# A change to a kernel

A Trainium2 kernel in raw Bass. Each change is traced through the code before it is run; then its result is given, and at the end why.

## The inputs

From the reference program:

~~~python
D_MODEL = 1024
BATCH = 1
SEQ = 256
DEPTH = 1
N_HEADS = 8
HEAD_DIM = 64
ATTN_WIDTH = N_HEADS * HEAD_DIM
MOBA_BLOCK = 256
MOBA_TOPK = 3
MOBA_Q_CHUNK = 64
POOL_WINDOWS = (2, 4, 8, 16)
POOL_GROUPS = len(POOL_WINDOWS)
POOL_WIDTH = D_MODEL // 2
POOL_GROUP_WIDTH = POOL_WIDTH // POOL_GROUPS
N_BRANCHES = 2
IN_WIDTH = 3 * ATTN_WIDTH + POOL_WIDTH + N_BRANCHES * D_MODEL
REL_BUCKETS = 32
REL_MAX_DIST = 128
N_EXPERT_GROUPS = 4
EXPERTS_PER_GROUP = 8
N_EXPERTS = N_EXPERT_GROUPS * EXPERTS_PER_GROUP
EXPERT_TOPK = 2
D_EXPERT = D_MODEL // 2
N_MOD = 6
EPS = 1e-6
NEG_INF = -1e30
DEPTH_2 = 2
HGRN_WIDTH = D_MODEL // 4
HGRN_HEADS = HGRN_WIDTH // HEAD_DIM
HGRN_CHUNK = 64
FOURIER_WIDTH = D_MODEL // 4
FOURIER_GROUPS = FOURIER_WIDTH // HEAD_DIM
ATTN_WIDTH_2 = D_MODEL // 2
ATTN_HEADS = ATTN_WIDTH_2 // HEAD_DIM
MIX_WIDTH = HGRN_WIDTH + FOURIER_WIDTH + ATTN_WIDTH_2
DILATED_PATTERNS = ((128, 1), (512, 4), (2048, 16))
ROPE_THETA = 10000.0
D_FF = 4 * D_MODEL
def setup_inputs(seed=0):
    out = dict(first_inputs(seed))
    for name, value in second_inputs(seed + 1).items():
        if name != "x":
            out[name + "_2"] = value
    return out
def setup_inputs(seed=0):
    import zlib
    import numpy as np
    out = dict(_drawn_inputs(seed))
    spreads = {}
    factors = {'norm1_g': 3.507,
     'b_gate': 8.0,
     'rel_bias': 2.692,
     'b_router_group': 8.0,
     'b_router_expert': 6.841,
     'attn_norm_w_2': 3.903,
     'hgrn_lower_bounds_2': 4.699,
     'final_norm_w_2': 2.698}
    for name, (base, spread) in spreads.items():
        noise = np.random.default_rng([zlib.crc32(name.encode()), seed]).standard_normal(out[name].shape)
        drawn = base * np.exp(spread * noise) if base else spread * noise
        out[name] = jnp.asarray(drawn.astype(out[name].dtype))
    for name, factor in factors.items():
        out[name] = (out[name] * factor).astype(out[name].dtype)
    return out
~~~

## The kernel

This version passes the check below. Parts that the changes do not touch are left out, as marked.

~~~python
import concourse.bass as bass
import concourse.mybir as mybir
import numpy as np
from concourse.alu_op_type import AluOpType as ALU
F32 = mybir.dt.float32
I32 = mybir.dt.int32
ACT = mybir.ActivationFunctionType
AX = mybir.AxisListType
P = 128
D = 1024
S = 256
KC = D // P
# ... lines 13 to 88 left out
    m[:, 1, NM - 1] = (r // BLOCK == t // BLOCK) & (r >= t)
    put("hmask", m)
    a = np.zeros((4, S, S))
    for g, w in enumerate(WINDOWS):
        for t in pos:
            lo = max(t + 1 - w, 0)
            a[g, lo:t + 1, t] = 1.0 / (t + 1 - lo)
            a[g, t, t] -= 1.0
    put("pool_a", a.reshape(4, ST, P, S).transpose(2, 0, 1, 3))
    return c
def slot_constants():
    row = np.arange(P)
    tri = (row[:, None] < row[None]).astype(np.float32)
    slots = np.arange(1, SLOTS + 1, dtype=np.float32)
    return np.concatenate([tri, np.broadcast_to(slots, (P, SLOTS))], 1)
def bias_table():
    m = np.arange(NB_ROW)
    n = np.maximum(m - (P - 1), 0)
    nf = np.maximum(n, 1).astype(np.float32)
    big = 16 + (np.log(nf / np.float32(16)) / np.float32(np.log(8.0)) * np.float32(16)).astype(np.int32)
    b = np.where(n < 16, n, np.minimum(big, BUCKETS - 1))
    t = np.zeros((BUCKETS + 1, NB_ROW), np.float32)
    past = m >= P - 1
    t[b[past], m[past]] = 1.0
    t[BUCKETS, ~past] = NEG
    return t
T_EXP = T_ADA + T_IN + T_BRANCH + T_OUT
T_LAYERS = T_EXP + NE * T_EXPERT
# ... lines 117 to 123 stand in the diff
    for t in range(N_TILES):
        n = t % R if t < T_EXP else (t - T_EXP) % (R + RX) if t < T_LAYERS else (t - T_LAYERS) % RL
        slot.append(n)
        use.append(uses.get(n, 0))
        before.append(last.get(n, -1))
        uses[n], last[n] = use[-1] + 1, t
    return slot, use, before
SLOT, USE, BEFORE = slots()
SEMS = ("x_in prm_in prm_late ones_set cst_in late_in tab_in pos_in pool_in row_out bias_in mask_in slots_in result_out slots_freed ada_freed "
        "cact_ready cact_spread ada_rows ada_acc squares sq_added recip root h_scaled h_shifted trig_ready rope_ready lb_diff lb_exp lb_step "
        "dve_step shift_routed rms_ready route_exp_in route_exp_out picked most_known x_moe xw x_out "
        "row_max row_exp prob mixed1 "
        "mix_half o_half col_a col_b pick_ready pickw_ready gathered x_dve gy_act gy_dve "
        "silu_done act_ready act_turned a_copied put_turned put_ready last_scattered "
        "over_ready over_filled over_diag over_cb over_cbs over_gate over_up over_silu over_mul over_a over_done over_h "
        "sig_ready forget log_in log_f keys cum_ready "
        "ex_in ex_out decay pair_half_0 pair_half_1 far_out at_ready at_sum placed o_square o_scaled hg_ready q_turned k_turned rot_b rot_a rot_ready folded "
        "last_recip last_root h_last score_max score_exp prob_ready hid_ready relu_done first_product sum_ready sum_used diff_ready x_down two_added").split()
class Count:
    def __init__(self, sem):
        self.sem, self.n = sem, 0
    def up(self, ins):
        ins.then_inc(self.sem, 1)
        self.n += 1
        return ins
class Use:
    def __init__(self, n, use, ap):
        self.n, self.use, self.ap = n, use, ap
class G:
    def __init__(self, nc, ctx, dram, out):
        self.nc, self.dram, self.out = nc, dram, out
        sem = lambda n: ctx.enter_context(nc.semaphore(n))
        self.s = {n: sem(n) for n in SEMS}
        self.slot_filled = [sem(f"slot_filled_{i}") for i in range(R + RX)]
        self.bank_full = [sem(f"bank_full_{i}") for i in range(8)]
        self.bank_free = [sem(f"bank_free_{i}") for i in range(8)]
        self.step = Count(self.s["dve_step"])
# ... lines 161 to 164 left out
        self.owed = 0
# ... lines 166 to 197 left out
    def take(self, e, key, n=None):
# ... lines 199 to 201 left out
        u = self.at[key] = Use(n, self.fills[n], self.bank[n][:, :])
# ... lines 203 to 208 left out
    def full(self, e, *key):
        u = self.at[key]
        e.wait_ge(self.bank_full[u.n], u.use + 1)
        return u.ap
    def read(self, key, ins):
        return ins.then_inc(self.bank_free[self.at[key].n], 1)
    def evac(self, e, *key):
        u = self.at[key]
        e.wait_ge(self.bank_free[u.n], u.use + 1)
    def last(self, u, ins):
        return ins.then_inc(self.bank_full[u.n], 1)
    def filled(self, e, t):
        e.wait_ge(self.slot_filled[SLOT[t]], 16 * (USE[t] + 1))
        return self.ring[SLOT[t]]
    def hand_back(self, ins):
        if self.owed:
            ins.then_inc(self.s["slots_freed"], 1)
            self.owed -= 1
        return ins
    def after(self, e):
        if self.step.n:
            e.wait_ge(self.step.sem, self.step.n)
# ... lines 231 to 233 left out
        self.add, self.causal, self.out, self.pbuf, self.ptbuf = add, causal, out, pbuf, ptbuf
# ... lines 235 to 239 left out
def memory(g):
# ... lines 241 to 267 left out
    g.sq = g.gate[:, 0:KC * S].rearrange("p (k t) -> p k t", k=KC)
# ... lines 269 to 298 left out
    g.sq2 = g.chunks("sq2", 8)
    g.rs2, g.scr2 = g.area("rs2", S)[:, :], g.area("scr2", S)[:, :]
# ... lines 301 to 306 left out
    g.xw = g.m_all[:, 0:KC * S].rearrange("p (k t) -> p k t", k=KC)
# ... lines 308 to 311 left out
    near = g.sq2.rearrange("p h t -> p (h t)")
# ... lines 313 to 320 left out
    g.hid = g.chunks("hid", 32)
    g.sums = [g.ring[RL + n] for n in range(2)]
    g.cq_turned, g.ck_turned = (g.ring[RL][:, n * 4 * S:(n + 1) * 4 * S].rearrange("p (c t) -> p c t", c=4) for n in range(2))
    near_cols = g.sq2.rearrange("p h t -> p (h t)")
    apart = lambda a, n: a[:, n * 512:(n + 1) * 512].rearrange("p (k t) -> p k t", k=4)
    g.h_diff = [apart(near_cols, n) for n in range(3)]
    rest = [apart(a, n) for a in (g.ring[RL + 2], g.ring[RL + 3], g.m_all[:, KC * S:2 * KC * S]) for n in range(4)]
    g.hid_diff = [rest[3 * b:3 * b + 3] for b in range(4)]
    g.pair_a, g.pair_c = g.AL[:, 0:256], g.AL[:, 256:768]
    g.t1_last = apart(near_cols, 3)
# ... lines 331 to 353 left out
def layer_tile(l, j):
    return T_LAYERS + l * T_LAYER + j
# ... lines 356 to 363 left out
    if old in ADA_TILES:
        sp.wait_ge(g.s["ada_freed"], ADA_TILES.index(old) + 1)
    elif old < T_EXP:
        sp.wait_ge(g.s["slots_freed"], OTHER_TILES.index(old) + 1)
    elif T_EXP <= old < T_LAYERS:
        n = old - T_EXP
        sp.wait_ge(g.s["col_b" if n % 2 else "col_a"], n // 2 + 1)
    else:
        sp.wait_ge(g.s["slots_freed"], len(OTHER_TILES) + old - T_LAYERS + 1)
def sp_program(sp, g):
    w = g.dram["weights"]
    sp.dma_start(g.x_t[:, :], g.dram["x"]).then_inc(g.s["x_in"], 16)
    for t in range(T_LAYERS):
        slot_free(sp, g, t)
        sp.dma_start(g.ring[SLOT[t]][:, :], w[t]).then_inc(g.slot_filled[SLOT[t]], 16)
    sp.wait_ge(g.s["most_known"], 1)
    most = sp.value_load(g.most[0:1, 0:1])
    with sp.If(most > CAP):
        with sp.Fori(0, PAIRS) as i:
            for ex in range(2):
                sp.wait_ge(g.s["over_done"], i * 2 + (ex + 1))
                for n in range(T_EXPERT):
                    t = T_EXP + 4 * (n // 2) + 2 * (n % 2) + ex
                    sp.dma_start(g.ring[n][:, :], w[bass.ds(i * 12 + t, 1)].rearrange("a p f -> (a p) f")).then_inc(g.s["over_filled"], 16)
        sp.wait_ge(g.s["over_done"], NE + 1)
    for t in range(T_LAYERS, N_TILES):
        slot_free(sp, g, t)
# ... lines 391 to 400 stand in the diff
    for k in range(last + 1):
        ins = e.matmul(u.ap[:, 0:S], g.c("ones"), sq[:, k, :], start=k == 0, stop=k == last)
    g.last(u, ins)
def pe_norm_last(e, g):
    u = g.take(e, ("ss", 6))
    for k in (0, KC - 2, KC - 1):
        if k == 0:
            e.wait_ge(g.s["sq_added"], ADDED[6])
        else:
            e.wait_ge(g.s["squares"], SQUARES[6] + k + 1)
        ins = e.matmul(u.ap[:, 0:S], g.c("ones"), g.sq2[:, k, :], start=k == 0, stop=k == KC - 1)
    g.last(u, ins)
def pe_norm_two(e, g):
    u = g.take(e, ("ss", 2))
    for n, sq in enumerate((g.sq2, g.sq3)):
        e.wait_ge(g.s["two_added"], n + 1)
# ... lines 417 to 423 stand in the diff
        ready(k)
        ins = e.matmul(u.ap[:, 0:S], w[:, k * width + j * P:k * width + (j + 1) * P], acts[:, k, :], start=k == 0, stop=k == kc - 1)
        if k < kc - 1:
            g.hand_back(ins)
    g.last(u, ins)
def pe_tokens(e, g, key, w, acts, ready):
    for tt in range(ST):
        u = g.take(e, (*key, tt))
        for k in range(KC):
            ready(k)
            ins = e.matmul(u.ap[:, 0:256], acts[:, k, tt * P:(tt + 1) * P], w[:, k * 256:(k + 1) * 256], start=k == 0, stop=k == KC - 1)
            if k < KC - 1:
                g.hand_back(ins)
        g.last(u, ins)
def pe_scores(e, g, A, c):
    for qt in range(ST):
        for j in range(2):
            lo, nk = DH * j, A.keys(qt)
            u = g.take(e, (A.name, "s", c, j, qt))
            A.qk_ready(e, c)
            g.last(u, e.matmul(u.ap[:, 0:nk], A.q[lo:lo + DH, c, qt * P:(qt + 1) * P], A.k[lo:lo + DH, c, 0:nk], start=True, stop=True))
def pe_turn(e, g, A, c):
    for j in range(2):
        u = g.take(e, (A.name, "t", c, j))
        e.wait_ge(g.s["prob"], A.base + 4 * c + 2 * j + 2)
        for n, (kt, qt) in enumerate(A.pieces()):
            pr = A.pbuf[(4 * c + 2 * j + qt) % 8]
# ... lines 451 to 473 left out
def pe_ada_rows(e, g, i):
    w = g.filled(e, ada_tile(FRONT[i]))
# ... lines 476 to 496 left out
def pe_unread(e, g, n):
    e.wait_ge(g.s["ones_set"], 1)
    twice = g.c("ones").unsqueeze(1).to_broadcast([P, 2, P])
    for i in range(n):
        e.matmul(g.bank[5][:, 0:S].rearrange("p (n t) -> p n t", n=2), g.c("ones"), twice, start=True, stop=True)
def pe_first(e, g, A):
# ... lines 503 to 505 left out
    def part(j, ks):
        w = g.filled(e, in_tile(j))
        for jj in range(2):
            if ks[0] == 0:
                qk[j, jj] = g.take(e, ("qk", 2 * j + jj))
            u = qk[j, jj]
            for k in ks:
                h_ready(e, g, 0, k)
                ins = e.matmul(u.ap[:, 0:S], w[:, k * 256 + jj * P:k * 256 + (jj + 1) * P], g.h[:, k, :], start=k == 0, stop=k == KC - 1)
                if k < KC - 1 and (k, jj) != (ks[0], 0):
# ... lines 516 to 518 left out
        if ks[-1] == KC - 1:
            g.owed += 1
# ... lines 521 to 527 left out
    pe_norm_added(e, g, 0)
# ... lines 529 to 556 left out
    for j in range(4):
        w = g.filled(e, in_tile(4 + j))
        pe_tokens(e, g, ("vu", j), w, g.h, ready)
        g.owed += 1
# ... lines 561 to 565 left out
    for j in range(8):
        w = g.filled(e, in_tile(8 + j))
        for jj in range(2):
            pe_chunk(e, g, ("gate", 2 * j + jj), w, jj, 256, KC, g.h, ready)
        g.owed += 1
# ... lines 571 to 588 left out
    for j in range(2):
        w = g.filled(e, branch_tile(j))
        for jj in range(4):
            pe_chunk(e, g, ("attn", 4 * j + jj), w, jj, 512, 4, g.att, lambda k: g.evac(e, "a", "m", k))
        g.owed += 1
        if j:
            pe_ada_step(e, g, 20)
    for j in range(2):
        w = g.filled(e, branch_tile(2 + j))
        for jj in range(4):
            pe_chunk(e, g, ("pool", 4 * j + jj), w, jj, 512, 4, g.pol, lambda k: g.evac(e, "pol", k))
        g.owed += 1
        if not j:
            pe_ada_step(e, g, 21)
    for j in range(4):
        w = g.filled(e, branch_tile(4 + j))
        for jj in range(2):
            pe_chunk(e, g, ("out", 2 * j + jj), w, jj, 256, KC, g.h, lambda k: e.wait_ge(g.s["mixed1"], k + 1), (2 * j + jj) % 4)
        g.owed += 1
# ... lines 608 to 613 left out
def pe_logits(e, g, k):
    e.wait_ge(g.s["h_scaled"], KC + k + 1)
    for tt in range(ST):
        u = g.take(e, ("z", tt), 4 + tt) if k == 0 else g.at["z", tt]
        ins = e.matmul(u.ap[:, 0:36], g.xs[:, k, tt * P:(tt + 1) * P], g.p("w_router", k * 36, 36), start=k == 0, stop=k == KC - 1)
# ... lines 619 to 622 left out
def pe_turn_tokens(e, g, n, bank):
    u = g.take(e, ("h_tok", n), bank)
    for j in range(4):
        k, tt = 4 * (n % 2) + j, n // 2
        e.wait_ge(g.s["h_scaled"], KC + k + 1)
        ins = e.transpose(u.ap[:, j * P:(j + 1) * P], g.xs[:, k, tt * P:(tt + 1) * P], g.c("ident"))
    g.last(u, ins)
def pe_keep_busy(e, g, n):
    u = g.take(e, ("unread",), 6)
    e.wait_ge(g.s["h_scaled"], 2 * KC)
    for i in range(n):
        ins = e.matmul(u.ap[:, 0:512], g.xs[:, 0, 0:P], g.xs[:, 0:2, :], start=True, stop=True)
    g.last(u, ins)
def pe_route(e, g):
# ... lines 637 to 642 left out
    for tt in range(ST):
        ins = e.matmul(u.ap[:, tt:tt + 1], g.sq[:, 0, tt * P:(tt + 1) * P], g.c("ones", 0, 1), start=tt == 0, stop=True, skip_group_check=True)
# ... lines 645 to 666 left out
def pe_columns(e, g, tile, bank, blocks, stat, first, last):
    pair = [g.filled(e, tile + ex) for ex in range(2)]
# ... lines 669 to 676 left out
    for oc in range(KC):
        ins = e.matmul(g.bank[4 + oc // 2][:, (oc % 2) * S:(oc % 2 + 1) * S], gy[:, oc * P:(oc + 1) * P], put[:, :],
                       start=p == oc % 2 == 0, stop=False, skip_group_check=True)
        if p == PAIRS - 1 and oc % 2 == 1:
            ins.then_inc(g.s["last_scattered"], 1)
def pe_experts(e, g):
    s = g.s
    assert g.owed == 0
# ... lines 685 to 754 left out
        for oc in range(KC):
# ... lines 756 to 761 left out
def pe_layer(e, g, l):
# ... lines 763 to 765 left out
    raw = lambda which: lambda k: e.wait_ge(s["xw"], KC * (2 * l + which) + k + 1)
    def project(tile, oc):
        w = g.filled(e, layer_tile(l, tile))
        for jj in range(2):
            pe_chunk(e, g, ("in", l, oc + jj), w, jj, 256, KC, g.h, ready)
        g.owed += 1
    def tokens(tile, j):
        w = g.filled(e, layer_tile(l, tile))
        pe_tokens(e, g, ("av", l, j), w, g.h, ready)
        g.owed += 1
    for tile in range(2):
        w = g.filled(e, layer_tile(l, tile))
        for jj in range(2):
            pe_chunk(e, g, ("in", l, 4 + 2 * tile + jj), w, jj, 256, KC, g.xw, raw(0))
            if tile == jj == 0 and l:
                pe_norm_added(e, g, n)
            if tile == 0 and jj == 1 and l == 0:
                pe_norm_two(e, g)
        g.owed += 1
# ... lines 785 to 789 left out
    w = g.filled(e, layer_tile(l, 6))
    pe_chunk(e, g, ("in", l, 14), w, 0, 256, KC, g.h, ready)
    pe_hgrn(e, g, l, 0, 1)
    pe_chunk(e, g, ("in", l, 15), w, 1, 256, KC, g.h, ready)
    g.owed += 1
# ... lines 795 to 806 left out
        ins = e.matmul(u.ap[:, c * S:(c + 1) * S], g.c("headones"), g.tmp4[:, c, :], start=True, stop=True)
# ... lines 808 to 816 left out
        g.last(u, ins)
    g.cycle, g.turn = range(4), 0
    out = []
    pe_layer_scores(e, g, l, 1)
    pe_layer_turn(e, g, l, 0)
    pe_layer_scores(e, g, l, 2, (6, 7))
    pe_out_first(e, g, l, out)
    pe_layer_turn(e, g, l, 1)
    pe_layer_mix(e, g, l, 0)
    pe_layer_scores(e, g, l, 3)
    pe_out_first(e, g, l, out)
    pe_layer_turn(e, g, l, 2)
    pe_layer_mix(e, g, l, 1)
    pe_out_first(e, g, l, out)
    pe_layer_turn(e, g, l, 3)
    pe_layer_mix(e, g, l, 2)
    pe_out_first(e, g, l, out)
    pe_layer_mix(e, g, l, 3)
    g.cycle, g.turn = range(8), 0
    for j in range(4):
        w = g.filled(e, layer_tile(l, 12 + j))
        for jj in range(2):
            for k in range(4, KC):
                g.evac(e, "m", l, k - 4)
                ins = e.matmul(out[j].ap[:, jj * S:(jj + 1) * S], w[:, k * 256 + jj * P:k * 256 + (jj + 1) * P], g.mix[:, k, :],
                               start=False, stop=k == KC - 1, skip_group_check=True)
                if k < KC - 1:
# ... lines 844 to 861 stand in the diff
def quarters(w):
    v = w[:, :].rearrange("p (j k i c) -> p j k i c", j=2, k=4, i=2)
    return [[v[:, j, :, i, :] for j in range(2)] for i in range(2)]
def token_quarters(a):
    return [[a[:, 4 * j:4 * j + 4, t * P:(t + 1) * P] for t in range(2)] for j in range(2)]
def seven_block(l, i):
    if i < UPS:
        return ("up7", l, i), 0, 1
    mp = (i - UPS) // 4
# ... lines 871 to 882 stand in the diff
            g.take(e, (*key, n))
    x, y = (g.at[(*key, n)] for n in range(2))
    e.wait_ge(g.s["diff_ready"], 5 * l + (1 if i < UPS else b + 2))
    def product(u, at, a, act, first):
        for k in range(4):
            ins = e.matmul(u.ap[:, at * P:(at + 1) * P], a[:, k, :], act[:, k, :], start=k == 0 and (of == 1 or (b == 0 and first)),
                           stop=k == 3 and b == of - 1, skip_group_check=of > 1)
            if k < 3:
                g.hand_back(ins)
        return ins
    product(x, 0, a11, b11, True)
    e.wait_ge(g.s["sum_ready"], SEVENS * l + i + 1)
    product(x, 2, s2, t2, False)
    product(y, 0, s1, t1, True)
    product(y, 1, s3, t3, False)
    product(y, 2, s4, b22, False).then_inc(g.s["sum_used"], 1)
    ins = product(x, 1, a12, b21, False)
    if b == of - 1:
        g.last(x, ins)
    ins = product(y, 3, a22, t4, False)
    if b == of - 1:
        g.last(y, ins)
    g.owed += 1
def pe_hgrn(e, g, l, dr, c):
    if c == 0:
        e.wait_ge(g.s["decay"], 16 * (2 * l + dr + 1))
        kt, qt = (0, 1) if dr == 0 else (1, 0)
# ... lines 910 to 1001 left out
def pe_out_first(e, g, l, out):
    j = len(out)
    w = g.filled(e, layer_tile(l, 12 + j))
    u = g.take(e, ("lout", l, j), 4 + j)
    for jj in range(2):
        for k in range(4):
# ... lines 1008 to 1011 left out
            e.matmul(u.ap[:, jj * S:(jj + 1) * S], w[:, k * 256 + jj * P:k * 256 + (jj + 1) * P], g.mix[:, k, :],
                     start=k == jj == 0, stop=False, skip_group_check=True)
# ... lines 1014 to 1028 left out
def act_norm(e, g, n, x, ready, sq, rs, scr):
    for k in range(KC):
        ready(k)
        e.activation(sq[:, k, :], x[:, k, :], ACT.Square).then_inc(g.s["squares"], 1)
    act_root(e, g, n, rs, scr)
def act_root(e, g, n, rs, scr):
    e.wait_ge(g.s["recip"], RECIPS[n])
    e.activation(rs, scr, ACT.Sqrt).then_inc(g.s["root"], 1)
# ... lines 1037 to 1050 left out
        ps = g.full(e, A.name, "m", c - 2)
# ... lines 1052 to 1054 left out
    ps = g.full(e, "rows", i)
# ... lines 1056 to 1059 left out
def act_first(e, g, A):
# ... lines 1061 to 1068 left out
    for j in range(4):
        e.activation(g.sq[:, 2 * j:2 * j + 2, :], g.x[:, 2 * j:2 * j + 2, :], ACT.Square).then_inc(s["squares"], 1)
    act_ada_rows(e, g, 0)
    act_ada_rows(e, g, 1)
    act_root(e, g, 0, g.rs, g.scr)
    for m in range(4):
# ... lines 1075 to 1078 left out
        for k in (2 * m, 2 * m + 1):
            e.wait_ge(s["h_scaled"], k + 1)
            e.activation(g.h[:, k, :], g.h[:, k, :], ACT.Identity, bias=g.mod[:, k:k + 1]).then_inc(s["h_shifted"], 1)
    e.dma_start(g.cst[:, P:early], g.dram["cst"][:, P:early]).then_inc(s["cst_in"], 16)
    e.dma_start(g.posi[:, :], g.dram["pos"].to_broadcast([P, S])).then_inc(s["pos_in"], 16)
    e.dma_start(g.tab[0:BUCKETS, :], g.dram["tab"][0:BUCKETS, :]).then_inc(s["tab_in"], 16)
    e.dma_start(g.tab_neg[0:HEADS, :], g.dram["tab"][BUCKETS:BUCKETS + 1, :].to_broadcast([HEADS, NB_ROW])).then_inc(s["tab_in"], 16)
# ... lines 1086 to 1089 left out
    for oc in range(8):
        ps = g.full(e, "qk", oc)
# ... lines 1092 to 1103 left out
        for oc in (2 * j, 2 * j + 1):
# ... lines 1105 to 1108 left out
        ps = g.full(e, "dif", gr)
        g.read(("dif", gr), e.copy(g.pbuf[gr], ps[:, 0:S]))
    for gr in range(4):
        ps = g.full(e, "pol", gr)
        g.read(("pol", gr), e.mul(g.pol[:, gr, :], ps[:, 0:S], g.p("pool_scale", gr, 1)))
    e.activation(g.small[:, 44:45], g.c("ones", 0, 1), ACT.Sqrt)
    for k in range(KC):
        g.evac(e, "out", k)
        e.activation(g.sq[:, k, :], g.x[:, k, :], ACT.Square).then_inc(s["squares"], 1)
    g.evac(e, "ss", 1)
    e.activation(g.rms, g.rms, ACT.Sqrt).then_inc(s["root"], 1)
# ... lines 1120 to 1150 left out
def act_layer(e, g, l):
    s = g.s
    if l == 0:
        for k in range(KC):
            e.wait_ge(s["x_moe"], k + 1)
            e.activation(g.sq2[:, k, :], g.x[:, k, :], ACT.Square).then_inc(s["squares"], 1)
            e.activation(g.sq3[:, k, :], g.x[:, k, :], ACT.Square, scale=g.p("gf", k, 1)).then_inc(s["squares"], 1)
        e.wait_ge(s["recip"], 3)
        e.activation(g.r1, g.inv1, ACT.Sqrt).then_inc(s["root"], 1)
        act_root(e, g, 2, g.rs2, g.scr2)
    else:
        act_norm(e, g, 4, g.x, lambda k: act_down(e, g, 0, k), g.sq2, g.rs2, g.scr2)
    def evict(oc):
        ps = g.full(e, "in", l, oc)[:, 0:S]
# ... lines 1165 to 1190 left out
    for oc in range(10, 14):
# ... lines 1192 to 1199 left out
    for oc in (2, 3):
# ... lines 1201 to 1212 left out
    for c in range(2):
        ps = g.full(e, "o", l, c)[:, 0:S]
        e.wait_ge(g.s["o_half"], 2 * l + c + 1)
        g.read(("o", l, c), e.copy(o[:, c, :], ps))
        g.evac(e, "o", l, c)
        e.activation(g.tmp4[:, c, :], o[:, c, :], ACT.Square).then_inc(s["o_square"], 1)
    for c in range(2):
        ps = g.full(e, "V", l, c)[:, 0:S]
        e.wait_ge(s["ex_in"], 32 * (l + 1))
        g.read(("V", l, c), e.copy(g.V[:, c, :], ps))
    act_layer_exp(e, g, l, 0)
    e.wait_ge(s["o_scaled"], 2 * l + 1)
    e.activation(inv, g.tmp4[:, 2:4, :], ACT.Sqrt).then_inc(s["root"], 1)
    tokens(2)
    for c in range(2):
        ps = g.full(e, "four", l, c)[:, 0:S]
        e.wait_ge(s["decay"], 32 * (l + 1))
        g.read(("four", l, c), e.copy(g.mix[:, 2 + c, :], ps))
    act_layer_exp(e, g, l, 1)
    act_layer_turn(e, g, l, 0)
    act_layer_exp(e, g, l, 2)
    act_layer_turn(e, g, l, 1)
    act_layer_mix(e, g, l, 0)
    act_layer_exp(e, g, l, 3)
    act_layer_turn(e, g, l, 2)
    act_layer_mix(e, g, l, 1)
    act_layer_turn(e, g, l, 3)
    act_layer_mix(e, g, l, 2)
# ... lines 1241 to 1250 stand in the diff
        e.wait_ge(s["relu_done"], UPS * l + i + 1)
        e.activation(two, two, ACT.Square).then_inc(s["hid_ready"], 1)
def act_first_product(e, g, key):
    x = g.full(e, *key, 0)
    e.copy(g.one_a, x[:, 0:P]).then_inc(g.s["first_product"], 1)
# ... lines 1256 to 1265 stand in the diff
        g.evac(e, "in", l, 10 + 4 * which + c)
    if l:
        e.wait_ge(g.s["sum_used"], SEVENS * l)
    for q in range(4):
        to = q ^ 1
        e.dma_start(dst[32 * to:32 * to + 32, :, :], src[32 * q:32 * q + 32, :, :]).then_inc(g.s["k_turned" if which else "q_turned"], 16)
def act_layer_exp(e, g, l, c):
    for h in (2 * c, 2 * c + 1):
        m, total = g.small[:, 4 * h:4 * h + 2], g.small[:, 4 * h + 2:4 * h + 4]
        e.wait_ge(g.s["score_max"], 8 * l + h + 1)
        for qt in range(ST):
            pr = g.prob[h % 4][:, qt * S:(qt + 1) * S]
            e.activation(pr, pr, ACT.Exp, bias=m[:, qt:qt + 1], accum_out=total[:, qt:qt + 1]).then_inc(g.s["score_exp"], 1)
def act_layer_turn(e, g, l, c):
    for h in (2 * c, 2 * c + 1):
        ps = g.full(e, "t", l, h)
        if h >= 4:
            g.full(e, "m", l, c - 2)
            e.wait_ge(g.s["mix_half"], 4 * (l + 1) + c - 1)
        g.read(("t", l, h), e.copy(g.prob_t[h % 4], ps))
def act_layer_mix(e, g, l, c):
    ps = g.full(e, "m", l, c)
    e.wait_ge(g.s["mix_half"], 4 * (l + 1) + c + 1)
    g.read(("m", l, c), e.copy(g.mix[:, 4 + c, :], ps[:, 0:S]))
def act_decay(e, g, l, dr, lv):
    u = NL * (2 * l + dr) + lv
    X = g.mix[:, 2 * (u % 2):2 * (u % 2) + 2, :]
# ... lines 1293 to 1298 left out
        ps = g.full(e, "far", l, dr, j)
        e.copy(g.AL[:, (4 * dr + 2 * j) * P:(4 * dr + 2 * j + 2) * P], ps[:, 0:2 * P]).then_inc(g.s["far_out"], 1)
        g.read(("far", l, dr, j), e.copy(AT[rows, j, :, :, 1 - dr, :], ps[rows, S:2 * S].rearrange("p (c s x) -> p c s x", c=2, s=ST)))
def act_program(e, g):
# ... lines 1303 to 1306 left out
        ps = g.full(e, "h_tok", n)
# ... lines 1308 to 1318 left out
    for k in range(KC):
        act_down(e, g, 1, k)
        e.activation(g.sq2[:, k, :], g.x[:, k, :], ACT.Square).then_inc(g.s["squares"], 1)
    for tt in range(ST):
        t = slice(tt * P, (tt + 1) * P)
        e.wait_ge(g.s["last_recip"], tt + 1)
        e.activation(g.rs2[:, t], g.scr2[:, t], ACT.Sqrt).then_inc(g.s["last_root"], 1)
# ... lines 1326 to 1329 left out
def dve_inv(e, g, key, ps, scr, n, scaled, done):
    ins = e.tensor_scalar(scr, ps, 1.0 / n, EPS, ALU.mult, ALU.add)
    g.read(key, ins)
    g.evac(e, *key)
    e.reciprocal(scr, scr).then_inc(g.s[done], 1)
def dve_norm(e, g, n, scale, h, rs, scr):
    ps = g.full(e, "ss", n)
    dve_inv(e, g, ("ss", n), ps[:, 0:S], scr, D, None, "recip")
def dve_scale(e, g, n, scale, h, rs, roots):
    e.wait_ge(g.s["root"], roots)
    for k in range(KC):
        e.scalar_tensor_tensor(out=h[:, k, :], in0=g.x[:, k, :], scalar=scale[:, k:k + 1], in1=rs, op0=ALU.mult,
                               op1=ALU.mult).then_inc(g.s["h_scaled"], 1)
# ... lines 1343 to 1356 left out
    ps = g.full(e, A.name, "s", c, j, qt)
# ... lines 1358 to 1361 left out
def dve_one_prob(e, g, A, s):
    pr, total = A.pbuf[s % 8][:, 0:A.keys(s % 2)], g.small[:, 2 * s + 1:2 * s + 2]
    e.wait_ge(g.s["row_exp"], A.base + s + 1)
    g.step.up(e.reciprocal(total, total))
    g.after(e)
    e.tensor_scalar(pr, pr, total, None, ALU.mult).then_inc(g.s["prob"], 1)
def dve_ada(e, g, n):
    w = g.filled(e, ada_tile(n))
    o = g.acc[n % 2][:, :]
    g.full(e, "ada", FRONT[n - 2] if n < 10 else n - 2)
    g.step.up(e.tensor_scalar(o, w[:, 0:256], g.cact[:, 0:1], None, ALU.mult))
    for k in range(1, KC):
        g.after(e)
        ins = e.scalar_tensor_tensor(out=o, in0=w[:, k * 256:(k + 1) * 256], scalar=g.cact[:, k:k + 1], in1=o, op0=ALU.mult, op1=ALU.add)
        if k < KC - 1:
            g.step.up(ins)
    ins.then_inc(g.s["ada_acc"], 1)
def dve_ada_bias(e, g, n):
    ps = g.full(e, "ada", n)
    g.read(("ada", n), e.tensor_tensor(g.mod[:, 2 * n:2 * n + 2], ps[:, 0:2], g.p("b_ada", 2 * n, 2), ALU.add))
def dve_first(e, g, A):
    s, step = g.s, g.step
    e.wait_ge(s["cact_ready"], 1)
    e.tensor_copy(g.spread, g.cact[:, :].unsqueeze(2).to_broadcast([P, KC, 32])).then_inc(s["cact_spread"], 1)
    e.wait_ge(s["prm_in"], 16)
    dve_bounds_first(e, g)
    for j in range(1, 4):
        dve_add_squares(e, g, 0, j, 2, g.sq)
    dve_norm(e, g, 0, None, g.h, g.rs, g.scr)
    for m in range(4):
# ... lines 1392 to 1394 left out
        two = slice(2 * m, 2 * m + 2)
        step.up(e.scalar_tensor_tensor(out=g.sc1[:, two], in0=g.mod[:, 8 + 2 * m:10 + 2 * m], scalar=1.0, in1=g.p("g1", 2 * m, 2),
                                       op0=ALU.add, op1=ALU.mult))
        g.after(e)
        e.wait_ge(s["root"], 1)
        for k in (2 * m, 2 * m + 1):
            e.scalar_tensor_tensor(out=g.h[:, k, :], in0=g.x[:, k, :], scalar=g.sc1[:, k:k + 1], in1=g.rs, op0=ALU.mult,
                                   op1=ALU.mult).then_inc(s["h_scaled"], 1)
# ... lines 1403 to 1406 left out
    ps = g.full(e, "row")
# ... lines 1408 to 1425 left out
    e.tensor_tensor(g.shift_parts.rearrange("p (k r) -> p k r", k=KC), g.p("w_router").rearrange("p (k r) -> p k r", k=KC),
                    g.mod[:, 24:32].unsqueeze(2).to_broadcast([P, KC, 36]), ALU.mult).then_inc(s["shift_routed"], 1)
# ... lines 1428 to 1431 left out
    for oc in range(KC):
# ... lines 1433 to 1438 left out
        ps = g.full(e, "attn", oc)
# ... lines 1440 to 1442 left out
    for oc in range(KC):
        if oc == 4:
            dve_ada_bias(e, g, 21)
        ps = g.full(e, "pool", oc)
# ... lines 1447 to 1451 left out
    step.up(e.scalar_tensor_tensor(out=g.sc2[:, :], in0=g.mod[:, 32:40], scalar=1.0, in1=g.p("g2"), op0=ALU.add, op1=ALU.mult))
    sc2_done = step.n
    for oc in range(KC):
        if oc in (0, 2):
            dve_ada(e, g, 22 + oc // 2)
        if oc > 1:
            dve_add_squares(e, g, 1, oc - 1, 1, g.sq)
        ps = g.full(e, "out", oc)
        g.read(("out", oc), e.scalar_tensor_tensor(out=g.x[:, oc, :], in0=ps[:, 0:S], scalar=g.mod[:, 16 + oc:17 + oc], in1=g.x[:, oc, :],
                                                   op0=ALU.mult, op1=ALU.add))
        if oc == 0:
            e.wait_ge(step.sem, sc2_done)
        g.evac(e, "out", oc)
        e.tensor_scalar(g.xs[:, oc, :], g.x[:, oc, :], g.sc2[:, oc:oc + 1], None, ALU.mult).then_inc(s["h_scaled"], 1)
        if oc in (3, 5):
            dve_ada_bias(e, g, 21 + oc // 2)
    dve_add_squares(e, g, 1, KC - 1, 1, g.sq)
    ps = g.full(e, "ss", 1)
    g.read(("ss", 1), e.tensor_scalar(g.rms, ps[:, 0:ST], 1.0 / D, EPS, ALU.mult, ALU.add))
    e.wait_ge(s["root"], 2)
    e.reciprocal(g.rms, g.rms).then_inc(s["rms_ready"], 1)
    e.sem_inc(s["recip"], 1)
def dve_angles(e, g):
    s, step = g.s, g.step
# ... lines 1476 to 1482 left out
    def d(ins):
        step.up(ins)
        g.after(e)
# ... lines 1486 to 1500 left out
def dve_bounds_first(e, g):
    s, step = g.s, g.step
    raw, m, e0 = g.p("lb_raw"), g.small[:, 48:52], g.small[:, 52:60]
    def d(ins):
        step.up(ins)
        g.after(e)
    d(e.tensor_tensor(m, raw[:, 0:4], raw[:, 4:8], ALU.max))
    d(e.tensor_tensor(e0[:, 0:4], raw[:, 0:4], m, ALU.subtract))
    e.tensor_tensor(e0[:, 4:8], raw[:, 4:8], m, ALU.subtract).then_inc(s["lb_diff"], 1)
def dve_bounds(e, g):
    s, step = g.s, g.step
    lb, m, e0, total = g.lb, g.small[:, 48:52], g.small[:, 52:60], g.small[:, 60:64]
    def d(ins):
        step.up(ins)
        g.after(e)
    step.up(e.tensor_tensor(g.gfw[:, :], g.p("gf"), g.p("layer", 0, KC), ALU.mult))
# ... lines 1517 to 1526 left out
def dve_route(e, g):
    s, step, rt = g.s, g.step, g.rt
# ... lines 1529 to 1531 left out
    bc = lambda a, n: a.unsqueeze(2).to_broadcast([P, ST, n])
# ... lines 1533 to 1537 left out
    def d(ins):
        step.up(ins)
        g.after(e)
    for tt in range(ST):
        ps = g.full(e, "z", tt)
# ... lines 1543 to 1548 left out
    first4 = g.c("first4").unsqueeze(1).to_broadcast([P, ST, GROUPS])
    first32 = g.c("first32").unsqueeze(1).to_broadcast([P, ST, NE])
# ... lines 1551 to 1557 left out
    oh4 = goh3.unsqueeze(3).to_broadcast([P, ST, GROUPS, PER_GROUP])
# ... lines 1559 to 1575 left out
    ps = g.full(e, "rank")
# ... lines 1577 to 1590 left out
    ps = g.full(e, "count")
# ... lines 1592 to 1596 left out
def dve_picks(e, g, p, dst, weighted, done):
# ... lines 1598 to 1604 left out
    ins.then_inc(g.s[done], 1)
def dve_slots_in(e, g, p, bank):
    for half in range(2):
        e.wait_ge(g.s["gathered"], 2 * p + half + 1)
        e.tensor_tensor(g.x_s[:, 512 * half:512 * half + 512].rearrange("p (k t) -> p k t", k=4),
                        g.bank[bank + half][:, :].rearrange("p (k t) -> p k t", k=4),
                        g.mod[:, 24 + 4 * half:28 + 4 * half].unsqueeze(2).to_broadcast([P, 4, P]), ALU.add).then_inc(g.s["x_dve"], 1)
# ... lines 1612 to 1650 left out
def dve_rs_scaled(e, g, n):
    e.wait_ge(g.s["root"], ROOTS[n])
    e.wait_ge(g.s["xw"], KC * (n - 1))
    for k in range(KC):
        e.tensor_tensor(g.h[:, k, :], g.xw[:, k, :], g.rs2, ALU.mult).then_inc(g.s["h_scaled"], 1)
def dve_add_two(e, g):
    added = [0, 0]
    for j in range(1, 4):
        for n, sq in enumerate((g.sq2, g.sq3)):
            e.wait_ge(g.s["squares"], SQUARES[2] + 4 * j + 3 + n)
            if j > 1:
                e.wait_ge(g.step.sem, added[n])
            g.step.up(e.tensor_tensor(sq[:, 0:2, :], sq[:, 0:2, :], sq[:, 2 * j:2 * j + 2, :], ALU.add))
            added[n] = g.step.n
    for n, sq in enumerate((g.sq2, g.sq3)):
        e.wait_ge(g.step.sem, added[n])
        e.tensor_tensor(sq[:, 0, :], sq[:, 0, :], sq[:, 1, :], ALU.add).then_inc(g.s["two_added"], 1)
def dve_norm_two(e, g):
    ps = g.full(e, "ss", 2)
    g.step.up(e.tensor_scalar(g.inv1, ps[:, 0:S], 1.0 / D, EPS, ALU.mult, ALU.add))
    g.after(e)
    e.reciprocal(g.inv1, g.inv1).then_inc(g.s["recip"], 1)
    e.wait_ge(g.s["recip"], 3)
    ins = e.scalar_tensor_tensor(out=g.inv12, in0=ps[:, S:2 * S], scalar=1.0 / D, in1=g.inv1, op0=ALU.mult, op1=ALU.mult)
    g.read(("ss", 2), ins)
    g.evac(e, "ss", 2)
    g.step.up(e.tensor_scalar(g.inv12, g.inv12, EPS, None, ALU.add))
    g.after(e)
    g.step.up(e.reciprocal(g.inv12, g.inv12))
    g.after(e)
    e.tensor_tensor(g.scr2, g.inv12, g.inv1, ALU.mult).then_inc(g.s["recip"], 1)
def dve_add_squares(e, g, n, j, per, sq=None):
    e.wait_ge(g.s["squares"], SQUARES[n] + j + 1)
    if j > 1:
        g.after(e)
    sq = g.sq2 if sq is None else sq
    to = sq[:, 0:per, :]
    ins = e.tensor_tensor(to, to, sq[:, j * per:(j + 1) * per, :], ALU.add)
    if j == (KC // per - 1 if n < 6 else KC - 3):
        ins.then_inc(g.s["sq_added"], 1)
    else:
        g.step.up(ins)
def dve_layer(e, g, l):
    s, step = g.s, g.step
# ... lines 1695 to 1701 left out
    else:
        dve_norm(e, g, n, None, g.h, g.rs2, g.scr2)
    e.wait_ge(s["root"], ROOTS[n])
    for c in range(4):
        if c == 2:
            dve_rs_scaled(e, g, n)
        ps = g.full(e, "in", l, 4 + c)
        g.read(("in", l, 4 + c), e.tensor_tensor(g.sg[:, c, :], ps[:, 0:S], g.rs2, ALU.mult))
# ... lines 1710 to 1718 left out
    lead = g.c("ones", 0, 1).to_broadcast([P, S])
    e.wait_ge(s["log_f"], l + 1)
    for c in range(4):
        rev = slice(None, None, -1) if c >= 2 else slice(None)
        e.tensor_tensor_scan(out=g.cum[:, c, rev], data0=lead, data1=g.sg[:, c, rev], initial=0.0, op0=ALU.mult,
                             op1=ALU.add).then_inc(s["cum_ready"], 1)
    dve_decay(e, g, l, 0)
    dve_pairs(e, g, l, 0)
    dve_decay(e, g, l, 1)
    if l == 0:
        for k in range(KC):
            e.scalar_tensor_tensor(out=g.x[:, k, :], in0=g.x[:, k, :], scalar=g.p("gf", k, 1), in1=g.r1, op0=ALU.mult,
                                   op1=ALU.mult).then_inc(s["x_out"], 1)
    dve_pairs(e, g, l, 1)
    e.wait_ge(s["at_ready"], 16 * (l + 1))
    e.tensor_tensor(g.D[1], g.D[0], g.D[1], ALU.add).then_inc(s["at_sum"], 1)
    cos, sin = (g.rope[:, o:o + S].unsqueeze(1).to_broadcast([P, 2, S]) for o in (0, S))
    for i in range(4):
        c = 2 * (i % 2)
        s2, r2 = (g.cq if i < 2 else g.ck)[:, c:c + 2, :], (g.cq_turned if i < 2 else g.ck_turned)[:, c:c + 2, :]
        e.wait_ge(s["q_turned" if i < 2 else "k_turned"], 64 * (l + 1))
        e.tensor_tensor(r2, r2, sin, ALU.mult).then_inc(s["rot_b"], 1)
        e.tensor_tensor(s2, s2, cos, ALU.mult).then_inc(s["rot_a"], 1)
        e.wait_ge(s["rot_b"], 4 * l + i + 1)
        e.wait_ge(s["rot_a"], 4 * l + i + 1)
        e.tensor_tensor(s2, s2, r2, ALU.add).then_inc(s["rot_ready"], 1)
    dve_layer_score(e, g, l, 0)
    dve_layer_score(e, g, l, 1)
    o, inv = g.sg[:, 0:2, :], g.sg[:, 2:4, :]
    ps = g.full(e, "os", l)[:, 0:2 * S].rearrange("p (c t) -> p c t", c=2)
# ... lines 1749 to 1755 stand in the diff
    e.tensor_tensor(g.mix[:, 0:2, :], o, g.gs, ALU.mult).then_inc(s["hg_ready"], 1)
    for h in range(2, 8):
        dve_layer_score(e, g, l, h)
        if h > 2:
            dve_layer_prob(e, g, l, h - 1)
    dve_layer_prob(e, g, l, 7)
    for j in range(4):
        ps = g.full(e, "lout", l, j)
        xs = g.x[:, 2 * j:2 * j + 2, :]
        if l == 0 and j == 0:
            e.wait_ge(s["x_out"], KC)
        g.read(("lout", l, j), e.tensor_tensor(xs, xs, ps.rearrange("p (c t) -> p c t", c=2), ALU.add))
# ... lines 1768 to 1801 stand in the diff
                dve_add_squares(e, g, 4 + 2 * l, 4, 1)
# ... lines 1803 to 1809 stand in the diff
                if oc > 0:
# ... lines 1811 to 1834 stand in the diff
        e.wait_ge(g.s["sum_used"], SEVENS * l + i - 1)
    g.step.up(e.tensor_tensor(s1, a21, a22, ALU.add))
    first = g.step.n
    g.step.up(e.tensor_tensor(s3, a11, a21, ALU.subtract))
    e.wait_ge(g.step.sem, first)
    g.step.up(e.tensor_tensor(s2, s1, a11, ALU.subtract))
    g.after(e)
    e.tensor_tensor(s4, a12, s2, ALU.subtract).then_inc(g.s["sum_ready"], 1)
def dve_differences(e, g, a, diff, t1=None):
    (b11, b12), (b21, b22) = token_quarters(a)
    t2, t3, t4 = diff
    g.step.up(e.tensor_tensor(t3, b22, b12, ALU.subtract))
    g.after(e)
    t1 = b12 if t1 is None else t1
    g.step.up(e.tensor_tensor(t1, b12, b11, ALU.subtract))
    g.after(e)
    g.step.up(e.tensor_tensor(t2, b22, t1, ALU.subtract))
    g.after(e)
    e.tensor_tensor(t4, b21, t2, ALU.subtract).then_inc(g.s["diff_ready"], 1)
def dve_seven(e, g, key, n, out):
    two = lambda a: a.rearrange("p (n t) -> p n t", n=2)
    twice = lambda a: a.unsqueeze(1).to_broadcast([P, 2, P])
    x = g.full(e, *key, 0)
    e.wait_ge(g.s["first_product"], n)
    g.read((*key, 0), e.tensor_tensor(two(out[:, 0:256]), twice(g.one_a), two(x[:, P:3 * P]), ALU.add))
    g.evac(e, *key, 0)
    y = g.full(e, *key, 1)
    g.step.up(e.tensor_tensor(two(g.pair_a), twice(out[:, P:2 * P]), two(y[:, 0:2 * P]), ALU.add))
    g.after(e)
    g.step.up(e.tensor_tensor(out[:, P:3 * P], g.pair_a, y[:, 2 * P:4 * P], ALU.add))
    g.read((*key, 1), e.tensor_tensor(out[:, 3 * P:4 * P], g.pair_a[:, P:2 * P], y[:, 0:P], ALU.add))
# ... lines 1866 to 1872 left out
    ps = g.full(e, "s", l, h)
# ... lines 1874 to 1876 left out
def dve_layer_prob(e, g, l, h):
    total = g.small[:, 4 * h + 2:4 * h + 4]
    e.wait_ge(g.s["score_exp"], 16 * l + 2 * h + 2)
    g.step.up(e.reciprocal(total, total))
    g.after(e)
    for qt in range(ST):
        pr = g.prob[h % 4][:, qt * S:(qt + 1) * S]
        ins = e.tensor_scalar(pr, pr, total[:, qt:qt + 1], None, ALU.mult)
# ... lines 1885 to 1893 left out
def dve_decay_gap(e, g, l, dr, lv):
# ... lines 1895 to 1897 left out
    if lv >= HALVED:
        e.wait_ge(s["decay"], 2 * u - 2)
        for c in range(2):
            cv, o = (a.rearrange("p (n h) -> p n h", h=BLOCK) for a in (g.cum[:, 2 * dr + c, :], X[:, c, :]))
            mid = cv[:, :, 1 + dr:2 + dr].to_broadcast([P, S // BLOCK, BLOCK])
# ... lines 1903 to 1908 left out
    mid = (cv[:, :, 0, hh - 1:hh] if dr == 0 else cv[:, :, 1, 0:1]).to_broadcast([P, nb, hh])
# ... lines 1910 to 1955 left out
def dve_last(e, g):
    s = g.s
    ps = g.full(e, "ss", 6)
    for tt in range(ST):
        t = slice(tt * P, (tt + 1) * P)
        g.step.up(e.tensor_scalar(g.scr2[:, t], ps[:, t], 1.0 / D, EPS, ALU.mult, ALU.add))
    for tt in range(ST):
        t = slice(tt * P, (tt + 1) * P)
        g.after(e)
        e.reciprocal(g.scr2[:, t], g.scr2[:, t]).then_inc(s["last_recip"], 1)
    for tt in range(ST):
# ... lines 1967 to 1969 left out
        e.tensor_tensor(half, g.xw[:, :, t], g.rs2[:, t].unsqueeze(1).to_broadcast([P, KC, P]), ALU.mult).then_inc(s["h_last"], 1)
def dve_program(e, g):
# ... lines 1972 to 1976 left out
    for k in range(KC + 1):
# ... lines 1978 to 1982 left out
        if k:
            e.wait_ge(g.s["x_moe"], k)
            e.tensor_scalar(g.xw[:, k - 1, :], g.x[:, k - 1, :], g.gfw[:, k - 1:k], None, ALU.mult).then_inc(g.s["xw"], 1)
# ... lines 1986 to 2005 left out
def pool_fold(e, g, l):
    for c in range(2):
        g.evac(e, "in", l, 8 + c)
    up, down = g.uT[:, :, 1:P], g.uT[:, :, S - 1:P:-1]
    e.tensor_copy(g.fold[:, :, :, 0], g.uT.rearrange("p c (n t) -> p c n t", n=2)[:, :, :, 0]).then_inc(g.s["folded"], 1)
    e.tensor_tensor(g.fold[:, :, 0, 1:P], up, down, ALU.add).then_inc(g.s["folded"], 1)
    e.tensor_tensor(g.fold[:, :, 1, 1:P], up, down, ALU.subtract).then_inc(g.s["folded"], 1)
# ... lines 2013 to 2094 left out
~~~

## The check

Each version is built for the chip and then run in the instruction-level simulator with its race detector on. The run must end, and the outputs must be finite and agree with the reference within bounds. A version can fail by a data race, a semaphore race, a deadlock, NaN or inf, wrong values, a read of memory that it has not written, or a refusal by the build. The simulator fills memory that was never written with NaN and refuses most reads of bytes that still belong to an earlier tile.

## Change 1, to the kernel above

~~~diff
--- before.py
+++ after.py
@@ -117,7 +117,8 @@
 PAIRS = NE // 2
 RX = 4
 RL = 8
-UPS = 14
+PLAIN = 1
+UPS = 16 - PLAIN
 SEVENS = UPS + 15
 def slots():
     slot, use, before, last, uses = [], [], [], {}, {}
@@ -391,10 +392,10 @@
         sp.dma_start(g.ring[SLOT[t]][:, :], w[t]).then_inc(g.slot_filled[SLOT[t]], 16)
 SQUARES = {0: 0, 1: 4, 2: 12, 3: 28, 4: 32, 5: 40, 6: 44}
 RECIPS = {0: 1, 1: 2, 2: 4, 3: 5, 4: 6, 5: 7, 6: 8}
-ROOTS = {0: 1, 1: 2, 2: 4, 3: 6, 4: 7, 5: 9, 6: 10}
+ROOTS = {0: 1, 1: 2, 2: 4, 4: 6}
 ADDED = {0: 1, 1: 2, 3: 3, 4: 4, 5: 5, 6: 6}
 def pe_norm_added(e, g, n):
-    sq = g.sq2 if n else g.sq
+    sq = {0: g.sq, 3: g.h, 5: g.h}.get(n, g.sq2)
     u = g.take(e, ("ss", n))
     e.wait_ge(g.s["sq_added"], ADDED[n])
     last = 0 if n in (4, 6) else 1
@@ -417,7 +418,7 @@
         ins = e.matmul(u.ap[:, n * S:(n + 1) * S], g.c("ones"), sq[:, 0, :], start=True, stop=True)
     g.last(u, ins)
 def h_ready(e, g, n, k):
-    e.wait_ge(g.s["h_shifted" if n < 2 else "h_scaled"], KC * n + k + 1)
+    e.wait_ge(g.s["h_shifted" if n < 2 else "h_scaled"], KC * (n if n < 2 else 1 + n // 2) + k + 1)
 def pe_chunk(e, g, key, w, j, width, kc, acts, ready, bank=None):
     u = g.take(e, key, bank)
     for k in range(kc):
@@ -844,18 +845,16 @@
                     g.hand_back(ins)
         g.last(out[j], ins)
         g.owed += 1
-    for j in range(2):
-        w = g.filled(e, layer_tile(l, 16 + j))
-        for jj in range(2):
-            oc = 2 * j + jj
-            pe_chunk(e, g, ("up", l, oc), w, jj, 256, KC, g.xw, raw(1))
-            if oc == 0:
-                pe_norm_added(e, g, n + 1)
-        g.owed += 1
+    w = g.filled(e, layer_tile(l, 16))
+    for jj in range(2):
+        pe_chunk(e, g, ("up", l, jj), w, jj, 256, KC, g.xw, raw(1))
+    g.owed += 1
     for i in range(SEVENS):
         pe_seven(e, g, l, i)
-    w = g.filled(e, layer_tile(l, 18 + SEVENS))
-    e.wait_ge(s["hid_ready"], UPS * (l + 1))
+        if i == 1:
+            pe_norm_added(e, g, n + 1)
+    w = g.filled(e, layer_tile(l, 16 + PLAIN + SEVENS))
+    e.wait_ge(s["hid_ready"], 16 * (l + 1))
     for jj in range(2):
         pe_chunk(e, g, ("down", l, jj), w, jj, 256, KC, g.hid[:, 24:32, :], lambda k: None)
     g.owed += 1
@@ -871,12 +870,12 @@
     return ("down7", l, mp), (i - UPS) % 4, 4 if mp < 3 else 3
 def pe_seven(e, g, l, i):
     key, b, of = seven_block(l, i)
-    w = g.filled(e, layer_tile(l, 18 + i))
+    w = g.filled(e, layer_tile(l, 16 + PLAIN + i))
     (a11, a12), (a21, a22) = quarters(w)
     s1, s2, s3, s4 = (g.sums[i % 2][:, n * 512:(n + 1) * 512].rearrange("p (k c) -> p k c", k=4) for n in range(4))
-    (b11, t1), (b21, b22) = token_quarters(g.h if i < UPS else g.hid[:, 8 * b:8 * b + 8, :])
+    (b11, t1), (b21, b22) = token_quarters(g.xw if i < UPS else g.hid[:, 8 * b:8 * b + 8, :])
     t2, t3, t4 = g.h_diff if i < UPS else g.hid_diff[b]
-    if i >= UPS and b == 3:
+    if i < UPS or b == 3:
         t1 = g.t1_last
     if b == 0:
         for n in range(2):
@@ -1241,10 +1240,14 @@
     act_layer_mix(e, g, l, 3)
     for j in range(4):
         g.evac(e, "lout", l, j)
-        e.activation(g.sq2[:, 2 * j:2 * j + 2, :], g.x[:, 2 * j:2 * j + 2, :], ACT.Square).then_inc(s["squares"], 1)
-    act_root(e, g, 3 + 2 * l, g.rs2, g.scr2)
+        e.activation(g.h[:, 2 * j:2 * j + 2, :], g.x[:, 2 * j:2 * j + 2, :], ACT.Square).then_inc(s["squares"], 1)
+    for jj in range(2):
+        ps = g.full(e, "up", l, jj)[:, 0:S]
+        g.read(("up", l, jj), e.activation(g.hid[:, jj, :], ps, ACT.Relu))
+        g.evac(e, "up", l, jj)
+    e.activation(g.hid[:, 0:2, :], g.hid[:, 0:2, :], ACT.Square).then_inc(s["hid_ready"], 1)
     for i in range(UPS):
-        two = g.hid[:, 4 + 2 * i:6 + 2 * i, :]
+        two = g.hid[:, 2 + 2 * i:4 + 2 * i, :]
         act_first_product(e, g, ("up7", l, i))
         g.evac(e, "up7", l, i, 1)
         e.activation(two, two, ACT.Relu).then_inc(s["relu_done"], 1)
@@ -1256,10 +1259,7 @@
 def act_down(e, g, l, k):
     if k % 2 == 0:
         act_first_product(e, g, ("down7", l, k // 2))
-    if k < 6:
-        e.wait_ge(g.s["x_down"], 3 * l + k // 2 + 1)
-    else:
-        g.evac(e, "down", l, k - 6)
+    e.wait_ge(g.s["x_down"], 5 * l + (k // 2 if k < 6 else k - 3) + 1)
 def act_turn_halves(e, g, l, which):
     src, dst = ((g.cq, g.cq_turned), (g.ck, g.ck_turned))[which]
     for c in range(4):
@@ -1749,7 +1749,7 @@
     dve_inv(e, g, ("os", l), ps, g.tmp4[:, 2:4, :], DH, None, "o_scaled")
     dve_layer_prob(e, g, l, 0)
     dve_layer_prob(e, g, l, 1)
-    e.wait_ge(s["root"], 5 + 3 * l)
+    e.wait_ge(s["root"], 5 + 2 * l)
     e.tensor_tensor(o, o, inv, ALU.mult).then_inc(s["o_scaled"], 1)
     e.wait_ge(s["o_scaled"], 2 * l + 2)
     g.evac(e, "in", l, 3)
@@ -1768,34 +1768,28 @@
         g.evac(e, "lout", l, j)
         for k in (2 * j, 2 * j + 1):
             e.tensor_scalar(g.xw[:, k, :], g.x[:, k, :], scale2[:, k:k + 1], None, ALU.mult).then_inc(s["xw"], 1)
-        if j > 1:
-            dve_add_squares(e, g, n + 1, j - 1, 2)
-    dve_add_squares(e, g, n + 1, 3, 2)
-    dve_weight_sums(e, g, l, 0)
+        if 1 <= j <= 2:
+            dve_weight_sums(e, g, l, j - 1)
+    e.wait_ge(s["xw"], KC * (2 * l + 2))
+    dve_differences(e, g, g.xw, g.h_diff, g.t1_last)
+    for j in range(1, 4):
+        dve_add_squares(e, g, n + 1, j, 2, g.h)
     dve_norm(e, g, n + 1, None, g.h, g.rs2, g.scr2)
-    dve_rs_scaled(e, g, n + 1)
-    e.wait_ge(s["h_scaled"], KC * (n + 2))
-    dve_differences(e, g, g.h, g.h_diff)
-    for oc in range(4):
-        ps = g.full(e, "up", l, oc)
-        g.read(("up", l, oc), e.tensor_tensor(g.hid[:, oc, :], ps[:, 0:S], g.rs2, ALU.mult))
-    for oc in range(4):
-        g.evac(e, "up", l, oc)
-        ins = e.scalar_tensor_tensor(out=g.hid[:, oc, :], in0=g.hid[:, oc, :], scalar=0.0, in1=g.hid[:, oc, :], op0=ALU.max,
-                               op1=ALU.mult)
-    step.up(ins)
-    chunks_done = step.n
     last, w1 = (g.p("gf2"), 0) if l else (g.prm, PRM["layer"][0] + 16)
-    dve_weight_sums(e, g, l, 1)
     for i in range(SEVENS):
         key, b, of = seven_block(l, i)
         if i < UPS:
-            dve_seven(e, g, key, (UPS + 4) * l + i + 1, g.hid[:, 4 + 2 * i:6 + 2 * i, :].rearrange("p c t -> p (c t)"))
+            dve_seven(e, g, key, (UPS + 4) * l + i + 1, g.hid[:, 2 + 2 * i:4 + 2 * i, :].rearrange("p c t -> p (c t)"))
         elif b == of - 1:
             mp = (i - UPS) // 4
             dve_seven(e, g, key, (UPS + 4) * l + UPS + mp + 1, g.pair_c)
             g.evac(e, *key, 1)
             two = g.x[:, 2 * mp:2 * mp + 2, :].rearrange("p c t -> p (c t)")
+            e.wait_ge(s["recip"], RECIPS[n + 1])
+            both = g.pair_c.rearrange("p (c t) -> p c t", c=2)
+            g.after(e)
+            step.up(e.tensor_tensor(both, both, g.scr2.unsqueeze(1).to_broadcast([P, 2, S]), ALU.mult))
+            g.after(e)
             ins = e.tensor_tensor(two, two, g.pair_c, ALU.add)
             if mp == 3:
                 step.up(ins)
@@ -1803,7 +1797,7 @@
                 dve_add_squares(e, g, 4 + 2 * l, 5, 1)
                 continue
             ins.then_inc(s["x_down"], 1)
-            e.wait_ge(s["x_down"], 3 * l + mp + 1)
+            e.wait_ge(s["x_down"], 5 * l + mp + 1)
             for oc in (2 * mp, 2 * mp + 1):
                 e.tensor_scalar(g.xw[:, oc, :], g.x[:, oc, :], last[:, w1 + oc:w1 + oc + 1], None, ALU.mult).then_inc(s["xw"], 1)
             for oc in (2 * mp - 2, 2 * mp - 1):
@@ -1811,24 +1805,24 @@
                     dve_add_squares(e, g, 4 + 2 * l, oc, 1)
         if i + 2 < SEVENS:
             dve_weight_sums(e, g, l, i + 2)
-        if i in (2, 6, 10, 13):
+        if i in (3, 7, 11, 14):
             done = i // 4
-            if done == 0:
-                e.wait_ge(step.sem, chunks_done)
-            e.wait_ge(s["hid_ready"], UPS * l + 4 * done + 2)
+            e.wait_ge(s["hid_ready"], 16 * l + 4 * done + 4)
             dve_differences(e, g, g.hid[:, 8 * done:8 * done + 8, :], g.hid_diff[done], g.t1_last if done == 3 else None)
     for jj in range(2):
         k = KC - 2 + jj
         ps = g.full(e, "down", l, jj)
         g.after(e)
-        g.read(("down", l, jj), e.tensor_tensor(g.x[:, k, :], g.x[:, k, :], ps[:, 0:S], ALU.add))
+        g.read(("down", l, jj), e.tensor_tensor(g.pair_a, ps[:, 0:S], g.scr2, ALU.mult))
         g.evac(e, "down", l, jj)
+        e.tensor_tensor(g.x[:, k, :], g.x[:, k, :], g.pair_a, ALU.add).then_inc(s["x_down"], 1)
+        e.wait_ge(s["x_down"], 5 * l + 4 + jj)
         e.tensor_scalar(g.xw[:, k, :], g.x[:, k, :], last[:, w1 + k:w1 + k + 1], None, ALU.mult).then_inc(s["xw"], 1)
     for k in (KC - 2, KC - 1):
         if l == 0:
             dve_add_squares(e, g, 4, k, 1)
 def dve_weight_sums(e, g, l, i):
-    w = g.filled(e, layer_tile(l, 18 + i))
+    w = g.filled(e, layer_tile(l, 16 + PLAIN + i))
     (a11, a12), (a21, a22) = quarters(w)
     s1, s2, s3, s4 = (g.sums[i % 2][:, n * 512:(n + 1) * 512].rearrange("p (k c) -> p k c", k=4) for n in range(4))
     if i >= 2 or l:
~~~

### Trace

1. The hunks in diff order.
- Constants: `UPS` 14 to 15, `PLAIN = 1`, `SEVENS` 29 to 30.
- `ROOTS`, `pe_norm_added`, `h_ready`: root counts, squares for norms 3 and 5 now in `g.h`, new h_scaled targets.
- `pe_layer`: one plain up tile (16), norm after seven block 1, down tile 16+PLAIN+SEVENS, hid_ready 16 per layer.
- `pe_seven`: tile 17+i, moving data `g.xw`, `t1_last` for ups.
- ACT: squares into `g.h`, root removed, plain Relu/Square into hid 0:2, ups into hid from 2; `act_down` waits x_down, 5 per layer.
- DVE: root wait 5+2l, weight sums inside the lout loop, differences of `xw`, norm without `dve_rs_scaled`, down results multiplied by `scr2`, new triggers 3, 7, 11, 14, x_down on the last two chunks.

2. Algebra. relu(r·u)² = r²·relu(u)², with r per token. `dve_inv` leaves `scr2` = 1/(ss/D+EPS) = r². The ups now use unnormalised `xw`, so every down output needs one factor `scr2`. Pairs 0 to 3 get it through `both`, chunks 6 and 7's remaining part through `ps[:, 0:S], g.scr2`. Pair mp=3 is scaled for b = 0..2 and the plain tile is scaled separately; the sum is right. All is fp32.

3. Tiles. Old layer: 18+29+1 = 48; new 17+30+1 = 48. Could `T_LAYER` follow `SEVENS`? `slots()` runs immediately after its definition and uses `N_TILES`, and the printed lines between `T_EXP` and `SLOT` define no `T_LAYER`, so it is fixed before `SEVENS`. Plain tile slicing `k*256 + jj*P` and `quarters` "(j k i c)" describe the same layout. Tile 17 was the plain tile for hid 2,3; seven i=0 now reads tile 17 and writes hid[2:4]. i=14 reads tile 31 and writes hid[30:32]. Downs run from tile 32, as before.

4. h_scaled. Increments: 8 in the first block, 8 from `g.xs`, 8 for n=2 (to 24), 8 for n=4 (to 32). `h_ready` n=2: 8·2+k+1, 17 to 24. n=4: 8·3+k+1, 25 to 32. Closed for printed waits.

5. root. 1, 2, then `r1` 3, n=2 4, layer 0's `inv` 5, n=4 6, layer 1's `inv` 7. `ROOTS[4]` = 6 and 5+2l = 5, 7 agree. `dve_last` uses last_root, so the dropped keys are not met in printed code.

6. Early weight sums. At lout j=1, tile 17 must be loaded; its slot was tile 9's. At j=2 tile 18 needs tile 10 freed. Can PE be waiting on DVE then? PE handed tiles up to 11 back before or in the lout matmuls (six credits for jj, k=4..6 of tile 12 alone), and the lout matmuls wait for none of this loop's results. No cycle. `sums[0]` overlays `cq_turned`; DVE's reads of it are before rot_ready, which the scores feeding lout needed. What else may lie in `ring[RL+1]` is not printed; everything ahead of lout has been consumed by then. For l=1, i=0 waits sum_used 29, the 29th being l=0's i=28, last user of `sums[0]`; i=1 waits 30. Correct, parity included.

7. Squares in `g.h`. ACT writes after `g.evac(e, "lout", l, j)`. Earlier PE reads of h precede the lout matmuls, and the Trainium skill (TensorE page) states that matmuls complete in program order; DVE's read of lout then frees the bank. DVE adds wait 28+j+1 for n=3 and 40+j+1 for n=5, with `g.after` from j=2. The last add gives sq_added 3 or 5; PE reads h[0] and h[1], as `last` is 1. Layer 1's `dve_rs_scaled` overwrites h only after DVE has had norm 3 full. Closed.

8. PE/DVE cycle around the norm? DVE sends sums 0 and 1, then diff_ready, then sq_added, then waits ss. PE runs up (banks 0,1), seven 0 (2,3), seven 1 (4,5), ss (6). Banks 4 to 6 were lout's, all freed in the loop. Both sevens need only sum_ready 1, 2 and diff_ready. Seven 2 takes 7 and 0; ACT frees 0 in its Relu. No deadlock. Takes from here total 2+30+1+10 = 43, old 4+1+28+10 = 43.

9. `xw` and differences. The wait `KC * (2 * l + 2)` is 16, then 32, matching 8+8 and 24+8. `t1_last` keeps b12 of xw intact for the plain chunks. `h_diff` and `t1_last` are sq2 columns; squares no longer go there in this phase. xw is rewritten only after down7 mp=0 is full, hence after all ups.

10. Is `t1_last` overwritten early at i=14 for hid_diff[3]? DVE has taken `g.full` of y of up7 14, and `product(y, 0, s1, t1)` precedes it on PE. Its last down use is mp=2, b=3. In layer 0, ACT rewrites sq2[6] for k=6 only at x_down 4. Safe.

11. hid_ready. One for plain plus 15. i=3 waits 4 (hid 0..7), i=7 waits 8, i=11 waits 12, i=14 waits 16. Layer 1 adds 16. At i=14 ACT needs only relu_done, already issued by DVE. `pe_seven`'s diff_ready targets 5l+1 and 5l+b+2 match one plus four. The plain Square follows both bank_free waits of the Relus it reads. Closed.

12. x_down. mp 0,1,2 give 1,2,3; mp=3 increments only step; jj gives 4,5. ACT k=6 waits 4, k=7 waits 5; DVE waits 4+jj. Layer 1 offset 5. Right.

13. `pair_c` and `pair_a`. After `evac(*key, 1)` and recip 5 or 7, `g.after` covers the step write of `pair_c`; the in-place multiply is stepped and waited for before the add. The next overwrite follows the x_down wait. `pair_a` is 256 wide, equal to S; jj=1 rewrites it after x_down 4, and before jj=0 the mp=3 evac and step cover its readers. PSUM supplies one tensor input, which the Trainium skill's PSUM page allows.

14. `scr2` life. ACT's n=2 root read ended before root 4, seen by DVE; n=3 rewrites it, down reads it, n=4 rewrites after x_down 5. In layer 1 the same holds with root 6, and `dve_last` follows. Whether `one_a` or another buffer shares its bytes lies in omitted lines; the printed `g.area("rs2", S)` and `area("scr2", S)` show separate named areas.

15. first_product uses (UPS+4)·l, 19 per layer on both sides. `act_first_product` reuses `one_a` after `evac(..., 1)`, unchanged.

16. No fault found. The riskiest new access is the late read of `scr2` in down, closed by `RECIPS[n + 1]` and the next norm's write being behind x_down. The remaining risk is omitted waits on h_scaled or root and omitted aliases. The forecast is that the version passes.

Verdict before the run: it passes the check (chance of passing: 85 in 100).

### Result

The version passed the check. It also gave the right result on a Trainium2 chip.

## Why change 1 passed

A near version failed with a data race:

~~~text
RaceCondition: Single-core race (core 0)
WRITE(hm_120) without proper synchronization with prior op READ(hm_120) which is PE instruction #2418, but this WRITE is only synchronized with PE instructions through #2409.
Prior Instruction I-3969 :  PE Matmult wait:S[xw]>=9 out=[dt.float32@bank1_set:[[512, 128], [1, 256]]] in=[dt.float32@hm_120_set:[[4096, 128], [1, 256]], dt.float32@ring0_set+128:[[2048, 128], [1, 128]]] start_tensor_calc=True stop_tensor_calc=False tile_size=(128, 128) tile_position=(0, 0) 
[cut]
~~~

From that version to this one:

~~~diff
--- before.py
+++ after.py
@@ -876,5 +876,5 @@
     (b11, t1), (b21, b22) = token_quarters(g.xw if i < UPS else g.hid[:, 8 * b:8 * b + 8, :])
     t2, t3, t4 = g.h_diff if i < UPS else g.hid_diff[b]
-    if i >= UPS and b == 3:
+    if i < UPS or b == 3:
         t1 = g.t1_last
     if b == 0:
@@ -1772,5 +1772,5 @@
             dve_weight_sums(e, g, l, j - 1)
     e.wait_ge(s["xw"], KC * (2 * l + 2))
-    dve_differences(e, g, g.xw, g.h_diff)
+    dve_differences(e, g, g.xw, g.h_diff, g.t1_last)
     for j in range(1, 4):
         dve_add_squares(e, g, n + 1, j, 2, g.h)
~~~

The easiest place to break is token half 1 of `g.xw`. The plain up chunk reads it through `pe_chunk(e, g, ("up", l, jj), w, jj, 256, KC, g.xw, raw(1))`, while DVE forms the differences from the same buffer. DVE waits only for its own `xw` count before that, and for nothing that shows the up matmuls are done. By default `dve_differences` has `t1 = b12`, so it writes b12 - b11 over `xw`.

The near version did that. Its message names a prior PE Matmult with `S[xw]>=9`, output in bank1 and input `ring0_set+128`. This fits layer 0, `("up", 0, 1)`, k = 0: `raw(1)` gives 8 + 0 + 1 = 9, and jj = 1 starts at column 128. It reads 256 tokens of `hm_120`. The WRITE was ordered only through PE #2409, before #2418. The writer's line is cut off, but the two versions differ only in where `t1` is written and read, so it is the `t1` subtract.

This version passes `g.t1_last`, so the result goes to the fourth 512-column part of `sq2`, and `pe_seven` reads it there under `if i < UPS or b == 3`. The squares have moved to `g.h`, so those columns are free. The rule that a write must be ordered after earlier reads by another engine comes from the message. That both engines run unordered without a semaphore is in the Trainium skill's architecture page.

The trace in hindsight. The forecast was right. Step 9 decided it: "`t1_last` keeps b12 of xw intact for the plain chunks", and step 10 closed the reuse of those columns. Step 11 is false where it says "ACT needs only relu_done, already issued by DVE": ACT's own Relu increments `relu_done`, and ACT also needs the up7 banks full, its own `first_product`, and DVE's release through `g.evac(e, "up7", l, i, 1)`. Step 15 is false for the downs after the first in "reuses `one_a` after `evac(..., 1)`": there `act_down` waits for `x_down`. Step 16 ranked `scr2` as the riskiest access; the near run shows a failure at `t1`. Steps 14 and 16 left aliases and waits in omitted lines open; the simulator pass settles them for the check, and the chip run gave the right result.

To carry over. When a change lets one engine feed matmuls from a buffer directly, check every helper on another engine that forms values in place in that buffer, its default output included, against the last matmul that reads the original.
